# A change to a kernel

A Trainium2 kernel in Tile for eight cores. Each change is traced through the code before it is run; then its result is given, and at the end why.

## The inputs

From the reference program:

~~~python
D_MODEL = 2048
BATCH = 1
SEQ = 256
DEPTH = 1
CHUNK = 64
MIX_WIDTH = D_MODEL
RET_HEADS = 4
RET_DIM = MIX_WIDTH // 2 // RET_HEADS
RET_WIDTH = RET_HEADS * RET_DIM
ATT_Q_HEADS = 16
ATT_KV_HEADS = 2
ATT_GROUP = ATT_Q_HEADS // ATT_KV_HEADS
ATT_DIM = (MIX_WIDTH - RET_WIDTH) // ATT_Q_HEADS
ATT_WIDTH = ATT_Q_HEADS * ATT_DIM
ATT_KV_WIDTH = ATT_KV_HEADS * ATT_DIM
WINDOW = 128
WINDOW_CHUNKS = WINDOW // CHUNK
D_FF = 5632
CONV_WIDTH = 3
RET_ROT_BASE = 10000.0
EPS = 1e-6
IN_WIDTH = 4 * RET_WIDTH + ATT_WIDTH + 2 * ATT_KV_WIDTH
N_MOD = 6
kernel_name = "hybrid_retention_swa_convglu_adaln"
_drawn_inputs = setup_float32
def setup_float32(seed: int = 0) -> dict:
    key = jax.random.key(0)
    ks = jax.random.split(key, 20)
    f32 = jnp.float32
    n = lambda k, shape, s: jax.random.normal(k, shape, f32) * s
    return {
        "x": n(ks[0], (BATCH, SEQ, D_MODEL), 1.0),
        "c": n(ks[1], (BATCH, D_MODEL), 1.0),
        "w_ada": n(ks[2], (DEPTH, D_MODEL, N_MOD * D_MODEL), 0.5 * D_MODEL ** -0.5),
        "b_ada": n(ks[3], (DEPTH, N_MOD * D_MODEL), 0.02),
        "g_mix": 1.0 + n(ks[4], (DEPTH, D_MODEL), 0.05),
        "w_in": n(ks[5], (DEPTH, D_MODEL, IN_WIDTH), D_MODEL ** -0.5),
        "b_in": n(ks[6], (DEPTH, IN_WIDTH), 0.02),
        "sinks": n(ks[7], (DEPTH, ATT_Q_HEADS), 1.0),
        "w_out": n(ks[8], (DEPTH, MIX_WIDTH, D_MODEL), MIX_WIDTH ** -0.5),
        "g_ffn": 1.0 + n(ks[9], (DEPTH, D_MODEL), 0.05),
        "w_up": n(ks[10], (DEPTH, D_MODEL, 2 * D_FF), D_MODEL ** -0.5),
        "w_conv": n(ks[11], (DEPTH, CONV_WIDTH, D_FF), CONV_WIDTH ** -0.5),
        "b_conv": n(ks[12], (DEPTH, D_FF), 0.02),
        "w_down": n(ks[13], (DEPTH, D_FF, D_MODEL), D_FF ** -0.5),
        "w_final_ada": n(ks[14], (D_MODEL, 2 * D_MODEL), 0.5 * D_MODEL ** -0.5),
        "b_final_ada": n(ks[15], (2 * D_MODEL,), 0.02),
        "g_final": 1.0 + n(ks[16], (D_MODEL,), 0.05),
    }
def setup_float32(seed=0):
    import zlib
    import numpy as np
    out = dict(_drawn_inputs(seed))
    spreads = {}
    factors = {'g_mix': 4.289, 'b_in': 6.597, 'sinks': 8.0, 'g_ffn': 3.695, 'b_conv': 8.0}
    for name, (base, spread) in spreads.items():
        noise = np.random.default_rng([zlib.crc32(name.encode()), seed]).standard_normal(out[name].shape)
        drawn = base * np.exp(spread * noise) if base else spread * noise
        out[name] = __import__('jax').numpy.asarray(drawn.astype(out[name].dtype))
    for name, factor in factors.items():
        out[name] = (out[name] * factor).astype(out[name].dtype)
    return out
def setup_inputs():
    return {k: jnp.asarray(v).astype(jnp.bfloat16) for k, v in setup_float32(0).items()}
~~~

## The kernel

This version passes the check below.

~~~python
import contextlib
import numpy as np
import ml_dtypes
import concourse.bass as bass
import concourse.tile as tile
from concourse import mybir
from concourse.kernels.custom_comms.operand import get_peer_info
from concourse.libnrt import ArmIdentity
from concourse.replica_groups import get_cc_xor_peer_info
F32 = mybir.dt.float32
BF = mybir.dt.bfloat16
AF = mybir.ActivationFunctionType
ALU = mybir.AluOpType
AX = mybir.AxisListType
EIGHT = ("core_a", "core_b", "hbm")
EPS = 1e-6
def input_shard_spec():
    return {
        "g_mix": (None, EIGHT),
        "g_ffn": (None, EIGHT),
        "g_final": (EIGHT,),
        "w_out": (None, None, EIGHT),
        "w_conv": (None, None, EIGHT),
        "b_conv": (None, EIGHT),
        "w_down": (None, EIGHT, None),
    }
def _tables():
    bf = ml_dtypes.bfloat16
    t = {}
    pos = np.arange(256, dtype=np.float64)
    freq = 10000.0 ** (-np.linspace(0.0, 1.0, 128))
    ang = freq[:, None] * pos[None, :]
    t["rot"] = np.stack([np.cos(ang), np.sin(ang)], axis=1).astype(bf)
    D = np.zeros((8, 128, 3, 128), np.float32)
    a = np.arange(128)
    for pid in range(8):
        h = pid // 2
        lg = np.log(1.0 - 2.0 ** (-5.0 - h))
        for b, (s0, t0) in enumerate([(0, 0), (0, 128), (128, 128)]):
            s = (s0 + a)[:, None]
            tt = (t0 + a)[None, :]
            ok = (s // 64) <= (tt // 64)
            D[pid, :, b, :] = np.where(ok, np.exp(lg * np.abs(tt - s)) / 16.0, 0.0)
    t["D"] = D.astype(bf)
    sel = np.zeros((8, 128, 128), np.float32)
    for pid in range(8):
        h = pid // 4
        for o in range(128):
            sel[pid, 64 * h + o % 64, o] = 1.0
    t["sel"] = sel.astype(bf)
    t["idb"] = np.eye(128, dtype=np.float32).astype(bf)
    t["idf"] = np.eye(128, dtype=np.float32)
    return t
def kernel(tc, ins, outs):
    nc = tc.nc
    G = [list(range(8))]
    out = outs[0]
    T = _tables()
    dt_rot = nc.inline_tensor(T["rot"], name="t_rot")
    dt_D = nc.inline_tensor(T["D"], name="t_D")
    dt_sel = nc.inline_tensor(T["sel"], name="t_sel")
    dt_idb = nc.inline_tensor(T["idb"], name="t_idb")
    dt_idf = nc.inline_tensor(T["idf"], name="t_idf")
    pid = nc.partition_id()
    p2 = pid % 2
    j = pid // 2
    stack = contextlib.ExitStack()
    stack.enter_context(tc.manual_schedule())
    sb = stack.enter_context(tc.sbuf_pool(name="sb", bufs=1))
    wk = stack.enter_context(tc.sbuf_pool(name="wk", bufs=2))
    adw = stack.enter_context(tc.sbuf_pool(name="adw", bufs=24))
    ps = stack.enter_context(tc.psum_pool(name="ps", bufs=1))
    def bank(shape, name, dt, tag, bufs):
        t = ps.tile([128, 512 * (4 // mybir.dt.size(dt))], dt, name=name, tag=tag, bufs=bufs)
        n = int(np.prod(shape[1:]))
        v = t[0 : shape[0], 0:n]
        return v if len(shape) == 2 else v.rearrange("p (a b) -> p a b", a=shape[1])
    def acc(shape, name, dt=F32):
        return bank(shape, name, dt, "acc", 5)
    def ms(shape, name, dt=F32):
        return bank(shape, name, dt, "ms", 2)
    W = 132
    KT = [128] * 5 + [64]
    own = 256 * pid
    off = [256 * j + 1024 * p2, 4096 + 256 * j - 2048 * p2, 5120 - p2 * (2048 - 256 * j)]
    def agbuf(name):
        return sb.tile([128, 8 * 2 * W], BF, name=name, tag="ag", bufs=8)
    inflight = []
    def wdma(out, in_, depth=4, after=None):
        d = nc.sync.dma_start(out=out, in_=in_)
        if after is not None:
            tc.add_manual_dep(
                d.ins,
                after.ins.name,
                mybir.DependencyInfo(mybir.DependencyClass.Sync, mybir.DependencyReason.DATA),
                reason="an exchange goes first",
            )
        if len(inflight) >= depth:
            tc.add_manual_dep(
                d.ins,
                inflight[-depth].ins.name,
                mybir.DependencyInfo(mybir.DependencyClass.Sync, mybir.DependencyReason.DATA),
                reason="few loads in flight",
            )
        inflight.append(d)
    wdn5 = sb.tile([128, 2048], BF, name="wdn5")
    cT = sb.tile([128, 16], BF, name="cT")
    nc.sync.dma_start(out=cT[:], in_=ins["c"][0, :].rearrange("(p k) -> p k", p=128))
    xr = [agbuf(f"xr{h}") for h in range(2)]
    def x_load(h):
        wdma(out=xr[h][:, 0:2048], in_=ins["x"][0, 128 * h : 128 * h + 128, :])
    idb = sb.tile([128, 128], BF, name="idb")
    nc.scalar.dma_start(out=idb[:], in_=dt_idb[:, :])
    idf = sb.tile([128, 128], F32, name="idf")
    nc.scalar.dma_start(out=idf[:], in_=dt_idf[:, :])
    negh = sb.tile([128, 1], F32, name="negh")
    onesf = sb.tile([128, 128], F32, name="onesf")
    vrow = sb.tile([65, 2560], BF, name="vrow")
    nc.vector.memset(vrow[32:33, 2112:2176], 0.0)
    voff = {}
    cur = {0: 0, 32: 0, 64: 0}
    def vload(name, src, n, a=None, pr=0, eng=None):
        o = cur[pr]
        voff[name] = (pr, o)
        dst = vrow[pr : pr + 1, o : o + n]
        if a is not None:
            dst = dst.rearrange("o (a b) -> o a b", a=a)
        (eng or nc.gpsimd).dma_start(out=dst, in_=src)
        cur[pr] += n
    vload(
        "b_ada", ins["b_ada"][0:1, :].rearrange("o (a b) -> o a b", a=6)[:, :, bass.ds(own, 256)], 1536, 6
    )
    vload("g_mix", ins["g_mix"][0:1, :], 256)
    nc.gpsimd.memset(negh[:], -0.5)
    nc.gpsimd.memset(onesf[:], 1.0)
    gsall = sb.tile([128, 8, 2], F32, name="gsall")
    shall = sb.tile([128, 8, 2], F32, name="shall")
    bufs1 = [agbuf(f"ag{i}") for i in range(6)]
    ss2all = [sb.tile([128, 8, 1], F32, name=f"ss2all{h}") for h in range(2)]
    qx = [sb.tile([128, 2, 128], BF, name=f"qx{h}") for h in range(2)]
    cst1 = contextlib.ExitStack()
    x2p = sb.tile([128, 8, 64], F32, name="x2p")
    x2t = sb.tile([128, 8, 64], F32, name="x2t")
    cc = cst1.enter_context(
        tc.collective(replica_groups=G, shared_outs=[gsall[:], shall[:], *[t[:] for t in (*qx, *ss2all, *bufs1)]], sems=10)
    )
    sems = list(cc.sems)
    for s in range(3):
        vload(f"b_in{s}", ins["b_in"][0:1, bass.ds(off[s], 256)], 256)
    wada = ins["w_ada"][0].rearrange("(p k) n -> p k n", p=128)
    wfin = ins["w_final_ada"].rearrange("(p k) n -> p k n", p=128)
    adaw = {}
    def ada_load(m, between=()):
        adaw[m] = []
        for q in range(4):
            if q < len(between):
                between[q]()
            t = adw.tile([128, 4, 256], BF, name=f"ada{m}_{q}", tag="w2k")
            src, c0 = (wada, m * 2048) if m < 6 else (wfin, (m - 6) * 2048)
            wdma(out=t[:], in_=src[:, 4 * q : 4 * q + 4, bass.ds(c0 + own, 256)])
            adaw[m].append(t)
    rot = sb.tile([128, 2, 256], BF, name="rot")
    Dt = sb.tile([128, 3, 128], BF, name="Dt")
    sel = sb.tile([128, 128], BF, name="sel")
    win = {}
    winv = ins["w_in"][0].rearrange("(k p) n -> p k n", p=128)
    def win_load(s, qs):
        for q in qs:
            t = adw.tile([128, 4, 256], BF, name=f"win{s}_{q}", tag="w2k")
            wdma(out=t[:], in_=winv[:, 4 * q : 4 * q + 4, bass.ds(off[s], 256)], depth=4)
            win[s, q] = t
    sinkr = sb.tile([1, 4], BF, name="sinkr")
    x_load(0)
    x_load(1)
    ada_load(1)
    win_load(0, range(2))
    ada_load(0)
    win_load(0, range(2, 4))
    wdma(out=rot[:], in_=dt_rot[:, :, :])
    win_load(2, range(4))
    wdma(out=sel[:], in_=dt_sel[bass.ds(pid, 1)].rearrange("o p t -> p (o t)"))
    win_load(1, range(4))
    wdma(out=Dt[:], in_=dt_D[bass.ds(pid, 1)].rearrange("o p b t -> p (o b) t"))
    ada_load(2)
    ada_load(4)
    wout = []
    for q in range(4):
        t = adw.tile([128, 4, 256], BF, name=f"wout{q}", tag="w2k")
        wdma(out=t[:], in_=ins["w_out"][0].rearrange("(k p) n -> p k n", p=128)[:, 4 * q : 4 * q + 4, :])
        wout.append(t)
    ada_load(3)
    GW = [384, 320]
    G0 = [0, 384]
    wup = {}
    wupv = ins["w_up"][0].rearrange("(k p) n -> p k n", p=128)
    for g in range(2):
        for q in range(8):
            wup[g, q] = sb.tile([128, 2, 2, GW[g]], BF, name=f"wup{g}_{q}")
    def wup_load(pieces, after=None):
        for g, q, ab in pieces:
            wdma(
                out=wup[g, q][:, :, ab, :],
                in_=wupv[:, 2 * q : 2 * q + 2, bass.ds(5632 * ab + G0[g] + 704 * pid, GW[g])],
                depth=4 if g == 0 else 5,
                after=after,
            )
            after = None
    wpieces = [(g, q, ab) for g in range(2) for q in range(8) for ab in range(2)]
    def gather(dst, src, rep="R p c -> S p R c"):
        r = sems.pop(0)
        inc = cc.remote_dma_broadcast_einops(dst, src, remote_sem=r, repeat=rep)
        cc.wait_inc(r, inc, acquire=[dst])
    def msggather(msg, buf):
        gather(buf[:].bitcast(F32).rearrange("p (r c) -> p r c", r=8), msg[:].rearrange("p c f -> p (c f)").bitcast(F32))
        return buf[:].rearrange("p (r c f) -> p r c f", r=8, c=2)
    def pairsend(h):
        r = sems.pop(0)
        for arm in tc.SwitchCoreId([mybir.EngineType.Pool], n=128):
            peer = get_cc_xor_peer_info(arm.logical, 1)
            cc.remote_dma(
                qx[h][:],
                rq[h][:],
                remote_sem=r,
                pid=peer.peer_pid,
                routing_id=peer.peer_routing_id,
                dma_engine_mask=peer.peer_dma_mask,
            )
        cc.wait_inc(r, peer.peer_dma_mask.bit_count(), acquire=[qx[h][:]])
    TK = [(0, 128), (128, 64), (192, 64)]
    def alltoall(dst, src):
        r = sems.pop(0)
        inc = cc.remote_dma_broadcast_einops(dst, src, remote_sem=r, rearrange="R p S f -> S p R f")
        cc.wait_inc(r, inc, acquire=[dst])
    def halfgather(src, buf):
        dst = buf[:, 0:2048].rearrange("p (r c f) -> p r c f", r=8, c=2)
        gather(dst, src, "R p c f -> S p R c f")
        return dst
    oneb = sb.tile([128, 1], BF, name="oneb")
    nc.vector.memset(oneb[:], 1.0)
    warmt = sb.tile([128, 256], BF, name="warmt")
    nc.vector.memset(warmt[:], 0.0)
    vcol = sb.tile([128, 64], F32, name="vcol")
    nc.vector.memset(vcol[:], 0.0)
    maskl = sb.tile([128, 64], BF, name="maskl")
    maskr = sb.tile([128, 64], BF, name="maskr")
    nc.vector.memset(maskl[:], 0.0)
    nc.vector.memset(maskr[:], 0.0)
    for r in (0, 64):
        nc.vector.memset(maskl[r : r + 1, :], 1.0)
        nc.vector.memset(maskr[r : r + 1, :], -1e30)
    onesb = sb.tile([128, 128], BF, name="onesb")
    nc.vector.memset(onesb[:], 1.0)
    onesrow = sb.tile([1, 128], BF, name="onesrow")
    nc.vector.memset(onesrow[:], 1.0)
    s2t = sb.tile([128, 2, 320], BF, name="s2t")
    glu = sb.tile([128, 6, 256], BF, name="glu")
    warmps = ps.tile([128, 512], F32, name="warmps", tag="warm", bufs=1)
    def warm(n):
        for _ in range(n):
            nc.tensor.matmul(warmps[:, 0:256], warmt[:, 0:128], warmt[:], start=True, stop=True)
    cth = sb.tile([128, 16], F32, name="cth")
    nc.scalar.activation(cth[:], cT[:], AF.Tanh, scale=0.5)
    cact2 = sb.tile([128, 16], F32, name="cact2")
    nc.vector.scalar_tensor_tensor(out=cact2[:], in0=cth[:], scalar=1.0, in1=cT[:], op0=ALU.add, op1=ALU.mult)
    cact = sb.tile([128, 16], BF, name="cact")
    nc.vector.tensor_scalar(out=cact[:], in0=cact2[:], scalar1=0.5, scalar2=None, op0=ALU.mult)
    hT = sb.tile([128, 16, 258], BF, name="hT", tag="hx")
    ss1 = sb.tile([128, 4], F32, name="ss1")
    xo = sb.tile([128, 2, 256], BF, name="xo")
    lo, hi = slice(0, 1024), slice(1024, 2048)
    rr1 = [sb.tile([128, 1], F32, name=f"rr_1{h}") for h in range(2)]
    def x_stats(h):
        x = xr[h][:, 0:2048]
        nc.scalar.activation(wdn5[:, lo], x[:, lo], AF.Square, accum_out=ss1[:, 2 * h : 2 * h + 1])
        nc.vector.tensor_tensor_reduce(
            out=wdn5[:, hi], in0=x[:, hi], in1=x[:, hi], scale=1.0, scalar=0.0, op0=ALU.mult, op1=ALU.add,
            accum_out=ss1[:, 2 * h + 1 : 2 * h + 2],
        )
        nc.scalar.copy(out=xo[:, h, :], in_=xr[h][:, bass.ds(own, 256)])
        v = sb.tile([128, 1], F32, name=f"rv_1{h}")
        nc.vector.tensor_tensor(out=v[:], in0=ss1[:, 2 * h : 2 * h + 1], in1=ss1[:, 2 * h + 1 : 2 * h + 2], op=ALU.add)
        nc.vector.tensor_scalar(out=v[:], in0=v[:], scalar1=1.0 / 2048, scalar2=EPS, op0=ALU.mult, op1=ALU.add)
        nc.gpsimd.tensor_tensor(out=rr1[h][:], in0=v[:], in1=negh[:], op=ALU.pow)
    def x_norm(h):
        x = xr[h][:, 0:2048]
        for s in (lo, hi):
            nc.vector.tensor_scalar(out=x[:, s], in0=x[:, s], scalar1=rr1[h][:], scalar2=None, op0=ALU.mult)
    def x_transpose(h, g):
        px = acc([128, 8, 128], f"px{h}{g}", BF)
        for k in range(8):
            kt = 8 * g + k
            nc.tensor.transpose(px[:, k, :], xr[h][:, 128 * kt : 128 * kt + 128], idb[:])
        cp = nc.scalar.copy if g else nc.vector.tensor_copy
        cp(out=hT[:, 8 * g : 8 * g + 8, 128 * h : 128 * h + 128], in_=px)
    def hscale():
        for k in range(16):
            v = hT[:, k, 0:256]
            gs = gsall[:, k // 2, k % 2 : k % 2 + 1]
            if k % 3 == 2:
                nc.scalar.activation(v, v, AF.Copy, scale=gs)
            else:
                nc.vector.tensor_scalar(out=v, in0=v, scalar1=gs, scalar2=None, op0=ALU.mult)
    warm(10)
    x_stats(0)
    vload("w_conv", ins["w_conv"][0:1].rearrange("o k f -> o (k f)"), 2112, pr=32)
    vload("b_conv", ins["b_conv"][0:1, :], 704, pr=64)
    x_stats(1)
    vload("g_ffn", ins["g_ffn"][0:1, :], 256, pr=64)
    vload("g_fin", ins["g_final"][:].rearrange("(o f) -> o f", o=1), 256, pr=64)
    vload(
        "b_fin",
        ins["b_final_ada"][:].rearrange("(o a b) -> o a b", o=1, a=2)[:, :, bass.ds(own, 256)],
        512,
        2,
        64,
    )
    nc.gpsimd.dma_start(out=sinkr[:], in_=ins["sinks"][0:1, bass.ds(4 * j, 4)])
    x_norm(0)
    x_norm(1)
    base = {0: 0, 32: 20, 64: 38}
    ccur = dict(base)
    pcol = {}
    def col(src, n=128):
        pr, src_ap = src
        c = ccur[pr]
        lc = c - base[pr]
        nc.tensor.matmul(pcol[pr][0:n, lc : lc + 1], src_ap, oneb[pr : pr + 1, 0:1], start=True, stop=True)
        ccur[pr] += 1
        return c
    def vsl(name, o, n=128):
        pr, v = voff[name]
        return pr, vrow[pr : pr + 1, v + o : v + o + n]
    def colcopy(pr, c0, c1):
        nc.vector.tensor_copy(out=vcol[:, c0:c1], in_=pcol[pr][:, c0 - base[pr] : c1 - base[pr]])
    C = {}
    def columns0():
        pcol[0] = ms([128, 20], "pcol0")
        for m in range(6):
            for ct in range(2):
                C["b_ada", m, ct] = col(vsl("b_ada", 256 * m + 128 * ct))
        for ct in range(2):
            C["g_mix", ct] = col(vsl("g_mix", 128 * ct))
        colcopy(0, 0, 14)
    def columns_in():
        pcol[0] = ms([128, 20], "pcoli")
        e = vsl("b_in0", 0, 256)[1].rearrange("o (c two) -> o two c", two=2)
        for eo in range(2):
            C["b_in", 0, eo] = col((0, e[:, eo, :]))
        for s in (1, 2):
            for ct in range(2):
                C["b_in", s, ct] = col(vsl(f"b_in{s}", 128 * ct))
        colcopy(0, 14, 20)
    sinkc = sb.tile([128, 4], F32, name="sinkc")
    nsink = sb.tile([128, 4], F32, name="nsink")
    wsum = sb.tile([128, 6], F32, name="wsum")
    cw = [20, 26, 32]
    def columns1():
        pcol[32] = ms([128, 20], "pcol32")
        for k in range(3):
            for f in range(6):
                C["w_conv", k, f] = col(vsl("w_conv", 704 * k + 128 * f))
        colcopy(32, 20, 38)
        nc.gpsimd.tensor_tensor(out=wsum[:], in0=vcol[:, 20:26], in1=vcol[:, 26:32], op=ALU.add)
        nc.gpsimd.tensor_tensor(out=wsum[:], in0=wsum[:], in1=vcol[:, 32:38], op=ALU.add)
    def columns2():
        pcol[64] = ms([128, 20], "pcol64")
        for f in range(6):
            C["b_conv", f] = col(vsl("b_conv", 128 * f))
        for m in range(2):
            for ct in range(2):
                C["b_ada", 6 + m, ct] = col(vsl("b_fin", 256 * m + 128 * ct))
        for nm in ("g_ffn", "g_fin"):
            for ct in range(2):
                C[nm, ct] = col(vsl(nm, 128 * ct))
        colcopy(64, 38, 52)
        psk = ms([128, 4], "psk")
        nc.tensor.matmul(psk[:], onesrow[:], sinkr[:], start=True, stop=True)
        nc.vector.tensor_copy(out=sinkc[:], in_=psk[:])
        nc.vector.tensor_scalar(out=nsink[:], in0=psk[:], scalar1=-1.0, scalar2=None, op0=ALU.mult)
    mod = sb.tile([128, 16], F32, name="mod")
    def ada(m):
        ada_mod(m, ada_mm(m))
    def ada_mm(m, pm=None, ks=range(16)):
        if pm is None:
            pm = ms([128, 2], f"pm{m}")
        for k in ks:
            for ct in range(2):
                nc.tensor.matmul(
                    pm[:, ct : ct + 1],
                    adaw[m][k // 4][:, k % 4, 128 * ct : 128 * ct + 128],
                    cact[:, k : k + 1],
                    start=k == 0 and ct == 0,
                    stop=k == 15 and ct == 1,
                )
        return pm
    def ada_mod(m, pm):
        c0 = C["b_ada", m, 0]
        nc.vector.tensor_tensor(out=mod[:, 2 * m : 2 * m + 2], in0=pm, in1=vcol[:, c0 : c0 + 2], op=ALU.add)
    def gscale(m, gname):
        t = sb.tile([128, 2], F32, name=f"gs{m}")
        c0 = C[gname, 0]
        nc.vector.scalar_tensor_tensor(
            out=t[:], in0=mod[:, 2 * m : 2 * m + 2], scalar=1.0, in1=vcol[:, c0 : c0 + 2], op0=ALU.add, op1=ALU.mult
        )
        return t
    def rstd_a(ssum, name, scale):
        n = ssum.shape[1]
        v = sb.tile([128, n], F32, name=f"rv_{name}")
        nc.vector.tensor_scalar(out=v[:], in0=ssum, scalar1=scale, scalar2=EPS, op0=ALU.mult, op1=ALU.add)
        r = sb.tile([128, n], F32, name=f"rr_{name}")
        for i in range(n):
            nc.gpsimd.tensor_tensor(out=r[:, i : i + 1], in0=v[:, i : i + 1], in1=negh[:], op=ALU.pow)
        return r
    def rstd_b(r, name, lhs, dst):
        d = wk.tile([128, 2, 128], BF, name=f"rd_{name}", tag="rd")
        nc.vector.tensor_scalar(out=d[:, 0, :], in0=idb[:], scalar1=r, scalar2=None, op0=ALU.mult)
        nc.vector.scalar_tensor_tensor(out=d[:, 1, :], in0=idb[:], scalar=r, in1=d[:, 0, :], op0=ALU.mult, op1=ALU.subtract)
        pb = ms([128, 128], f"pb_{name}")
        for i in range(2):
            nc.tensor.matmul(pb[:], lhs[:], d[:, i, :], start=i == 0, stop=i == 1)
        nc.scalar.copy(out=dst, in_=pb[:])
    columns0()
    warm(16)
    pm1 = ada_mm(1, None, range(8))
    x_transpose(0, 0)
    ada_mm(1, pm1, range(8, 12))
    x_transpose(0, 1)
    ada_mm(1, pm1, range(12, 16))
    ada_mod(1, pm1)
    gs1 = gscale(1, "g_mix")
    gather(gsall[:], gs1[:])
    x_transpose(1, 0)
    x_transpose(1, 1)
    columns_in()
    columns1()
    nc.gpsimd.memset(s2t[:, :, 0:64], 0.0)
    nc.gpsimd.memset(glu[64:128, 5, :], 0.0)
    hscale()
    bias1 = sb.tile([128, 6], F32, name="bias1")
    def proj_banks(s):
        return [acc([128, 257], f"pj{s}{o}") for o in range(2)]
    def wcol(s, k, o):
        w = win[s, k // 4][:, k % 4, :]
        if s == 0:
            return w.rearrange("p (c two) -> p two c", two=2)[:, o, :]
        return w[:, 128 * o : 128 * o + 128]
    def proj(s, ks, pp, n=257):
        for k in ks:
            for o in range(2):
                nc.tensor.matmul(pp[o][:, 0:n], wcol(s, k, o), hT[:, k, 0:n], start=k == 0, stop=k == 15)
    def proj_sh(s):
        psh = ms([128, 2], f"psh{s}")
        for k in range(16):
            for o in range(2):
                nc.tensor.matmul(
                    psh[:, o : o + 1], wcol(s, k, o), hT[:, k, 256:257], start=k == 0 and o == 0, stop=k == 15 and o == 1
                )
        proj_bias(s, psh)
    def proj_bias(s, src):
        c0 = C["b_in", s, 0]
        nc.vector.tensor_tensor(out=bias1[:, 2 * s : 2 * s + 2], in0=src, in1=vcol[:, c0 : c0 + 2], op=ALU.add)
    def proj_ev(s, pp):
        c0 = C["b_in", s, 0]
        b = bias1[:, 2 * s : 2 * s + 2]
        dst = s1t[:, :, 0:256] if s == 1 else s2t[:, :, 64:320]
        for o in range(2):
            nc.vector.tensor_tensor(out=b[:, o : o + 1], in0=pp[o][:, 256:257], in1=vcol[:, c0 + o : c0 + o + 1], op=ALU.add)
        nc.vector.tensor_scalar(out=dst[:, 0, :], in0=pp[0][:, 0:256], scalar1=b[:, 0:1], scalar2=None, op0=ALU.add)
        nc.scalar.activation(dst[:, 1, :], pp[1][:, 0:256], AF.Identity, bias=b[:, 1:2])
    def rb_b(rb, n):
        return rb[:].unsqueeze(1).to_broadcast([128, n, 128])
    rq = [sb.tile([128, 2, 128], BF, name=f"rq{h}") for h in range(2)]
    def seg0(h, p):
        tok = slice(128 * h, 128 * h + 128)
        ua = wk.tile([128, 2, 128], F32, name=f"ua{h}", tag="ua")
        ub = wk.tile([128, 2, 128], F32, name=f"ub{h}", tag="ub")
        for u, z in ((ua, 0), (ub, 1)):
            for o in range(2):
                nc.vector.scalar_tensor_tensor(
                    out=u[:, o, :], in0=p[o][:, tok], scalar=bias1[:, o : o + 1], in1=rot[:, o ^ z, tok], op0=ALU.add, op1=ALU.mult
                )
        nc.vector.tensor_tensor(out=rq[h][:, 0, :], in0=ua[:, 0, :], in1=ua[:, 1, :], op=ALU.subtract)
        nc.vector.tensor_tensor(out=rq[h][:, 1, :], in0=ub[:, 0, :], in1=ub[:, 1, :], op=ALU.add)
    s1t = sb.tile([128, 2, 256], BF, name="s1t")
    warm(4)
    p0 = proj_banks(0)
    proj(0, range(8), p0, 256)
    ada(0)
    gather(shall[:], mod[:, 0:2])
    proj(0, range(8, 16), p0, 256)
    xT = sb.tile([128, 2, 256], BF, name="xT")
    nc.gpsimd.memset(wdn5[64:128, :], 0.0)
    nc.vector.tensor_copy(out=hT[:, :, 256], in_=shall[:].rearrange("p r c -> p (r c)"))
    proj_sh(0)
    columns2()
    pp2 = proj_banks(2)
    proj(2, range(16), pp2)
    seg0(0, p0)
    pairsend(0)
    seg0(1, p0)
    pairsend(1)
    p1 = proj_banks(1)
    proj(1, range(6), p1)
    proj_ev(2, pp2)
    vn = sb.tile([128, 2, 256], BF, name="vn")
    kd = sb.tile([128, 320], BF, name="kd")
    vw = sb.tile([128, 4, 64], BF, name="vw")
    both = [sb.tile([128, 2, 2, 128], BF, name=f"both{h}") for h in range(2)]
    mixm = [sb.tile([128, 2, 128], BF, name=f"mixm{h}") for h in range(2)]
    S, st, po, pro, pss = {}, {}, {}, {}, {}
    wk2 = {}
    def wt(shape, dt, name, h):
        t = wk.tile(shape, dt, name=f"{name}{h}", tag=name)
        wk2[name, h] = t
        return t
    gg = [sb.tile([128, 2, 128], F32, name=f"gg{h}") for h in range(2)]
    def att_common():
        pk = ms([128, 320], "pk")
        nc.tensor.matmul(pk[:], sel[:], s2t[:, 0, :], start=True, stop=True)
        nc.scalar.copy(out=kd[:], in_=pk[:])
        pv = ms([128, 4, 64], "pvw")
        for c_ in range(4):
            nc.tensor.matmul(pv[:, c_, :], s2t[:, 1, 64 * c_ : 64 * c_ + 128], sel[:, 0:64], start=True, stop=True)
        nc.vector.tensor_copy(out=vw[:], in_=pv[:])
    def ret_gate(h):
        g = s2t[:, :, 64 + 128 * h : 192 + 128 * h]
        tg = wk.tile([128, 2, 128], BF, name=f"tg{h}", tag="tg")
        nc.scalar.activation(tg[:], g, AF.Tanh, scale=0.5)
        nc.vector.scalar_tensor_tensor(out=gg[h][:], in0=tg[:], scalar=1.0, in1=g, op0=ALU.add, op1=ALU.mult)
    def ret_scores():
        pst = acc([128, 3, 128], "pst")
        for i, (sblk, h) in enumerate([(0, 0), (0, 1), (1, 1)]):
            for eo in range(2):
                nc.tensor.matmul(
                    pst[:, i, :],
                    rq[sblk][:, eo, :],
                    qx[h][:, eo, :],
                    start=eo == 0,
                    stop=eo == 1,
                )
        st[0] = pst
    def ret_decay():
        t = sb.tile([128, 3, 128], BF, name="STt")
        nc.vector.tensor_tensor(out=t[:], in0=st[0][:], in1=Dt[:], op=ALU.mult)
        st[0] = t
    def att_scores(h):
        S[h] = [acc([128, 2, 128], f"S{h}{hb}") for hb in range(2)]
        for ct in range(2):
            for hb in range(2):
                rows = slice(64 * hb, 64 * hb + 64)
                for cc_ in range(2):
                    c_ = 2 * h + cc_
                    masked = c_ == 0
                    nc.tensor.matmul(
                        S[h][hb][64 * cc_ : 64 * cc_ + 64, ct, :],
                        s1t[rows, ct, 64 * c_ : 64 * c_ + 64],
                        kd[rows, 64 * c_ : 64 * c_ + 128],
                        start=True,
                        stop=not masked,
                    )
                    if masked:
                        nc.tensor.matmul(S[h][hb][0:64, ct, 0:64], maskl[rows, :], maskr[rows, :], start=False, stop=True)
    def vnat(h):
        tok = slice(128 * h, 128 * h + 128)
        pvn = ms([128, 256], f"pvn{h}", BF)
        for ct in range(2):
            nc.tensor.transpose(pvn[:, 128 * ct : 128 * ct + 128], s1t[:, ct, tok], idb[:])
        nc.scalar.copy(out=vn[:, h, :], in_=pvn[:])
    def att_max(h):
        mx = wt([128, 2, 2], F32, "mx", h)
        for hb in range(2):
            nc.vector.tensor_reduce(out=mx[:, :, hb], in_=S[h][hb][:], axis=AX.X, op=ALU.max)
        ngm = wt([128, 4], F32, "ngm", h)
        nc.vector.scalar_tensor_tensor(
            out=ngm[:], in0=mx[:].rearrange("p a b -> p (a b)"), scalar=-0.125, in1=nsink[:], op0=ALU.mult, op1=ALU.min
        )
        es = wt([128, 4], F32, "es", h)
        nc.vector.tensor_tensor(out=es[:], in0=sinkc[:], in1=ngm[:], op=ALU.add)
    def att_exp(h):
        P = wt([128, 4, 128], BF, "P", h)
        den = wt([128, 4], F32, "den", h)
        ngm, es = wk2["ngm", h], wk2["es", h]
        nc.scalar.activation(es[:], es[:], AF.Exp)
        for hh in range(4):
            nc.scalar.activation(
                P[:, hh, :], S[h][hh % 2][:, hh // 2, :], AF.Exp, scale=0.125, bias=ngm[:, hh : hh + 1], accum_out=den[:, hh : hh + 1]
            )
    def att_den(h):
        den, es = wk2["den", h], wk2["es", h]
        nc.vector.tensor_tensor(out=den[:], in0=den[:], in1=es[:], op=ALU.add)
        rden = wt([128, 4], F32, "rden", h)
        nc.vector.reciprocal(rden[:], den[:])
    def att_norm(h, hs=range(4)):
        P, rden = wk2["P", h], wk2["rden", h]
        for hh in hs:
            nc.vector.tensor_scalar(out=P[:, hh, :], in0=P[:, hh, :], scalar1=rden[:, hh : hh + 1], scalar2=None, op0=ALU.mult)
    def att_tr(h):
        P = wk2["P", h]
        pT = ms([128, 4, 128], f"pT{h}", BF)
        for hh in range(4):
            nc.tensor.transpose(pT[:, hh, :], P[:, hh, :], idb[:])
        wk2["pT", h] = pT
    def att_trcp(h):
        PT = wt([128, 4, 128], BF, "PT", h)
        nc.vector.tensor_copy(out=PT[:], in_=wk2["pT", h])
    def att_pv(h):
        PT = wk2["PT", h]
        po = acc([128, 2, 128], f"po{h}")
        for hh in range(4):
            for cc_ in range(2):
                hb = hh % 2
                nc.tensor.matmul(
                    po[64 * hb : 64 * hb + 64, hh // 2, 64 * cc_ : 64 * cc_ + 64],
                    vw[:, 2 * h + cc_, :],
                    PT[:, hh, 64 * cc_ : 64 * cc_ + 64],
                    start=True,
                    stop=True,
                )
        nc.scalar.copy(out=both[h][:, 0], in_=po[:])
    ssr = sb.tile([128, 2], F32, name="ssr")
    def ret_out(h):
        if h == 0:
            pro[0] = acc([128, 2, 256], "pro")
        p = pro[0][:, h, :]
        blocks = [(0, 0)] if h == 0 else [(0, 1), (1, 2)]
        for i, (sblk, b) in enumerate(blocks):
            nc.tensor.matmul(p, st[0][:, b, :], vn[:, sblk, :], start=i == 0, stop=i == len(blocks) - 1)
    def ret_sq(h):
        p = pro[0][:, h, :]
        sq = wk.tile([128, 256], BF, name=f"rsq{h}", tag="rsq")
        nc.scalar.activation(sq[:], p, AF.Square, accum_out=ssr[:, h : h + 1])
    def ret_norm(h):
        v = sb.tile([128, 1], F32, name=f"rov{h}")
        r = sb.tile([128, 1], F32, name=f"ror{h}")
        nc.vector.tensor_scalar(out=v[:], in0=ssr[:, h : h + 1], scalar1=4.0 / 256, scalar2=4.0 * EPS, op0=ALU.mult, op1=ALU.add)
        nc.gpsimd.tensor_tensor(out=r[:], in0=v[:], in1=negh[:], op=ALU.pow)
        wk2["r", h] = r
    def ret_on(h):
        att_pv(h)
        on = wk.tile([128, 256], BF, name=f"on{h}", tag="on")
        nc.vector.tensor_scalar(out=on[:], in0=pro[0][:, h, :], scalar1=wk2["r", h][:], scalar2=None, op0=ALU.mult)
        p = ms([128, 2, 128], f"pon{h}", BF)
        for ct in range(2):
            nc.tensor.transpose(p[:, ct, :], on[:, 128 * ct : 128 * ct + 128], idb[:])
        wk2["pon", h] = p
    def ret_fin(h):
        nc.vector.tensor_tensor(out=both[h][:, 1], in0=wk2["pon", h], in1=gg[h][:], op=ALU.mult)
    mixop = {}
    def mixsend(h):
        mixop[h] = nc.vector.tensor_copy(out=mixm[h][:], in_=both[h][:, bass.ds(p2, 1)].rearrange("p o c t -> p (o c) t"))
        return halfgather(mixm[h][:], bufs1[2 + h])
    x2 = sb.tile([128, 2, 256], F32, name="x2")
    m2 = [None, None]
    msg2 = [sb.tile([128, 2, W], BF, name=f"msg2_{h}") for h in range(2)]
    for h in range(2):
        nc.gpsimd.memset(msg2[h][:, :, 128:W], 0.0)
    def wup_mm(h, g, ks=range(16), banks=None):
        N = 129 if h == 0 else 128
        nb = 3 if g == 0 else 2
        pa, pb = banks or (acc([128, 3, W], f"pa{h}{g}"), acc([128, 3, W], f"pbb{h}{g}"))
        for k in ks:
            w = wup[g, k // 2]
            r = m2[h][:, k // 2, k % 2, 0:N]
            for i in range(3):
                l = w[:, k % 2, 0, 128 * i : 128 * i + 128] if (g == 0 or i < 2) else wtail[:, k, :]
                nc.tensor.matmul(pa[:, i, 0:N], l, r, start=k == 0 and i == 0, stop=k == 15 and i == 2)
                if i < nb:
                    nc.tensor.matmul(
                        pb[:, i, 0:N], w[:, k % 2, 1, 128 * i : 128 * i + 128], r, start=k == 0 and i == 0, stop=k == 15 and i == nb - 1
                    )
        return pa, pb
    def xscale(h, gs2):
        t = wk.tile([128, 2, 128], F32, name=f"xts{h}", tag="ua")
        for ct in range(2):
            nc.scalar.activation(t[:, ct, :], pxo[:, ct, 128 * h : 128 * h + 128], AF.Copy, scale=gs2[:, ct : ct + 1])
        return t
    def outproj(h, mixall, xts):
        tok = slice(128 * h, 128 * h + 128)
        msg = msg2[h]
        ps_ = [acc([128, 128], f"pw{h}{o}") for o in range(2)]
        for o in range(2):
            for i in range(16):
                R, ct = i // 2, i % 2
                k = (R // 2) * 2 + ct + (0 if R % 2 else 8)
                nc.tensor.matmul(ps_[o], wout[k // 4][:, k % 4, 128 * o : 128 * o + 128], mixall[:, R, ct, :], start=i == 0, stop=i == 15)
            mixop[2 + h] = nc.vector.scalar_tensor_tensor(
                out=msg[:, o, 0:128], in0=ps_[o], scalar=gtgs[:, o : o + 1], in1=xts[:, o, :], op0=ALU.mult, op1=ALU.add
            )
        m2[h] = msggather(msg, bufs1[4 + h])
        sq = wk.tile([128, 2, 128], BF, name=f"sq2{h}", tag="rsq2")
        for ct in range(2):
            nc.vector.scalar_tensor_tensor(
                out=x2[:, ct, tok], in0=ps_[ct], scalar=mod[:, 4 + ct : 5 + ct], in1=xT[:, ct, tok], op0=ALU.mult, op1=ALU.add
            )
            nc.scalar.activation(sq[:, ct, :], x2[:, ct, tok], AF.Square)
        return sq
    def sumsq2(h, sq):
        pss = ms([128, 1], f"pss2{h}")
        for ct in range(2):
            nc.tensor.matmul(pss[:], sq[:, ct, :], oneb[:], start=ct == 0, stop=ct == 1)
        ss = sb.tile([128, 1], F32, name=f"ss2{h}")
        nc.vector.tensor_copy(out=ss[:], in_=pss[:])
        gather(ss2all[h][:], ss[:])
    def step(*gens):
        for g in gens:
            next(g, None)
    att_common()
    ret_gate(0)
    ret_gate(1)
    proj(1, range(6, 16), p1)
    ret_scores()
    proj_ev(1, p1)
    att_scores(0)
    vnat(0)
    ret_decay()
    vnat(1)
    att_max(0)
    att_scores(1)
    ret_out(0)
    ret_out(1)
    att_exp(0)
    ret_sq(0)
    att_max(1)
    warm(4)
    ada_mm(2, warmps[:, 256:258])
    ada_mm(4, warmps[:, 260:262])
    pxo = ms([128, 2, 256], "pxo", BF)
    for h in range(2):
        for ct in range(2):
            nc.tensor.transpose(pxo[:, ct, 128 * h : 128 * h + 128], xo[:, h, 128 * ct : 128 * ct + 128], idb[:])
    ret_sq(1)
    att_exp(1)
    att_den(0)
    att_norm(0, (0, 1))
    ret_norm(0)
    att_norm(0, (2, 3))
    ret_norm(1)
    warm(3)
    att_tr(0)
    att_trcp(0)
    warm(4)
    ret_on(0)
    att_den(1)
    att_norm(1, (0, 1))
    ret_fin(0)
    mixA = mixsend(0)
    wup_load(wpieces[0:2], mixop[0])
    att_norm(1, (2, 3))
    warm(4)
    att_tr(1)
    ada_mod(2, warmps[:, 256:258])
    ada_mod(4, warmps[:, 260:262])
    warm(2)
    att_trcp(1)
    ret_on(1)
    gs2 = gscale(4, "g_ffn")
    gtgs = sb.tile([128, 2], F32, name="gtgs")
    nc.vector.tensor_tensor(out=gtgs[:], in0=gs2[:], in1=mod[:, 4:6], op=ALU.mult)
    ret_fin(1)
    mixB = mixsend(1)
    wup_load(wpieces[2:5], mixop[1])
    warm(2)
    ada_mm(3, warmps[:, 264:266])
    warm(2)
    ada_mod(3, warmps[:, 264:266])
    nc.vector.tensor_copy(out=msg2[0][:, :, 128], in_=mod[:, 6:8])
    xts0 = xscale(0, gs2)
    nc.scalar.copy(out=xT[:], in_=pxo[:])
    xts1 = xscale(1, gs2)
    silu1 = sb.tile([128, 1], F32, name="silu1")
    nc.scalar.activation(silu1[:], negh[:], AF.Silu)
    sqA = outproj(0, mixA, xts0)
    wup_load(wpieces[5:], mixop[2])
    wdn = {}
    for hh in range(2):
        for k in range(6):
            src = ins["w_down"][0, 128 * k : 128 * k + KT[k], 1024 * hh : 1024 * hh + 1024]
            if k == 5:
                wdma(out=wdn5[0:64, 1024 * hh : 1024 * hh + 1024], in_=src)
                wdn[k, hh] = wdn5[:, 1024 * hh : 1024 * hh + 1024]
            else:
                t = adw.tile([128, 4, 256], BF, name=f"wdn{k}_{hh}", tag="w2k")
                v = t[:].rearrange("p a b -> p (a b)")
                wdma(out=v, in_=src)
                wdn[k, hh] = v
    ada_load(5)
    ada_load(7)
    ada_load(6)
    sqB = outproj(1, mixB, xts1)
    sumsq2(0, sqA)
    banks0 = wup_mm(0, 0, range(8))
    sumsq2(1, sqB)
    x2pv = x2p[:].rearrange("p s (c t) -> p c s t", c=2)
    for t0, n in TK:
        a = t0 // 8
        for ct in range(2):
            nc.vector.tensor_copy(
                out=x2pv[:, ct, :, a : a + n // 8], in_=x2[:, ct, t0 : t0 + n].rearrange("p (s t) -> p s t", s=8)
            )
    cst1.close()
    wtail = sb.tile([128, 16, 128], BF, name="wtail", tag="hx", padded_shape=[128, 16, 258])
    abuf = sb.tile([128, 6, 258], BF, name="abuf")
    biasu = sb.tile([128, 12], F32, name="biasu")
    cst = sb.tile([128, 6], F32, name="cst")
    rb2 = [sb.tile([128, 128], F32, name=f"rb2_{h}") for h in range(2)]
    def late_views():
        pt_, rt_, yt_ = [[agbuf(f"{nm}{h}") for h in range(2)] for nm in ("part", "red", "yall")]
        def cut3(t, r):
            v = [t[0][:, 0:2048], t[1][:, 0:1024], t[1][:, 1024:2048]]
            return [a.rearrange("p (r f) -> p r f", r=8) for a in v]
        part, red = cut3(pt_, 8), cut3(rt_, 8)
        yall = [
            yt_[0][:, 0:2048].rearrange("p (r c) -> p r c", r=8),
            yt_[1][0:64, 0:2048].rearrange("p (r c) -> p r c", r=8),
            agbuf("yall2")[0:64, 0:2048].rearrange("p (r c) -> p r c", r=8),
        ]
        return part, yall, red
    def wup_ev(h, g, pa, pb):
        tok = slice(128 * h, 128 * h + 128)
        nb = 3 if g == 0 else 2
        f0 = 3 * g
        if h == 0:
            nc.vector.tensor_copy(out=biasu[:, f0 : f0 + nb], in_=pa[:, 0:nb, 128])
            nc.vector.tensor_copy(out=biasu[:, 6 + f0 : 6 + f0 + nb], in_=pb[:, 0:nb, 128])
            if g == 1:
                nc.vector.tensor_copy(out=biasu[0:64, 5:6], in_=pa[0:64, 2, 128:129])
                nc.vector.tensor_copy(out=biasu[0:64, 11:12], in_=pa[64:128, 2, 128:129])
            for pr, fs in [(128, slice(f0, f0 + 3))] if g == 0 else [(128, slice(3, 5)), (64, slice(5, 6))]:
                nc.vector.tensor_tensor(out=cst[0:pr, fs], in0=biasu[0:pr, fs], in1=wsum[0:pr, fs], op=ALU.mult)
                nc.vector.tensor_tensor(out=cst[0:pr, fs], in0=cst[0:pr, fs], in1=vcol[0:pr, 38 + fs.start : 38 + fs.stop], op=ALU.add)
                for z in range(2):
                    nc.vector.tensor_scalar(out=abuf[0:pr, fs, z], in0=biasu[0:pr, fs], scalar1=-1.0, scalar2=None, op0=ALU.mult)
        rb = rb2[h]
        bb = wk.tile([128, 3, 128], F32, name=f"bb{h}{g}", tag="bb")
        at = slice(2 + 128 * h, 130 + 128 * h)
        nc.vector.tensor_tensor(out=abuf[:, f0 : f0 + nb, at], in0=pa[:, 0:nb, 0:128], in1=rb_b(rb, nb), op=ALU.mult)
        if g == 1:
            nc.vector.tensor_tensor(out=abuf[0:64, 5, at], in0=pa[0:64, 2, 0:128], in1=rb[0:64, :], op=ALU.mult)
            nc.vector.tensor_tensor(out=bb[0:64, 2, :], in0=pa[64:128, 2, 0:128], in1=rb[64:128, :], op=ALU.mult)
        nc.vector.tensor_tensor(out=bb[:, 0:nb, :], in0=pb[:, 0:nb, 0:128], in1=rb_b(rb, nb), op=ALU.mult)
        cv = wk.tile([128, 3, 128], F32, name=f"cv{h}{g}", tag="cv")
        a0 = 128 * h
        for i in range(3):
            f, pr = f0 + i, KT[f0 + i]
            nc.scalar.activation(
                cv[0:pr, i, :],
                abuf[0:pr, f, a0 + 2 : a0 + 130],
                AF.Identity,
                scale=vcol[0:pr, cw[2] + f : cw[2] + f + 1],
                bias=cst[0:pr, f : f + 1],
            )
        for i in range(3):
            f, pr = f0 + i, KT[f0 + i]
            for k in (1, 0):
                nc.vector.scalar_tensor_tensor(
                    out=cv[0:pr, i, :],
                    in0=abuf[0:pr, f, a0 + k : a0 + k + 128],
                    scalar=vcol[0:pr, cw[k] + f : cw[k] + f + 1],
                    in1=cv[0:pr, i, :],
                    op0=ALU.mult,
                    op1=ALU.add,
                )
            nc.scalar.activation(cv[0:pr, i, :], cv[0:pr, i, :], AF.Silu)
        for i in range(3):
            f, pr = f0 + i, KT[f0 + i]
            nc.vector.scalar_tensor_tensor(
                out=glu[0:pr, f, tok], in0=bb[0:pr, i, :], scalar=biasu[0:pr, 6 + f : 7 + f], in1=cv[0:pr, i, :], op0=ALU.add, op1=ALU.mult
            )
    tmask = sb.tile([128, 16], F32, name="tmask")
    nc.vector.tensor_reduce(out=tmask[:], in_=idf[:].rearrange("p (t a) -> p t a", a=8), axis=AX.X, op=ALU.add)
    def rstd2(h):
        s = wk.tile([128, 1], F32, name=f"sm_2{h}", tag="sm")
        nc.vector.tensor_reduce(out=s[:], in_=ss2all[h][:].rearrange("p r o -> p (r o)"), axis=AX.X, op=ALU.add)
        return rstd_a(s[:], f"2{h}", 1.0 / 2048)
    ra = rstd2(0)
    banks1 = wup_mm(1, 0, range(8))
    rbb = rstd2(1)
    wup_mm(0, 0, range(8, 16), banks0)
    rstd_b(ra[:], "20", onesb, rb2[0][:])
    rstd_b(rbb[:], "21", onesb, rb2[1][:])
    wup_ev(0, 0, *banks0)
    for q in range(8):
        nc.gpsimd.tensor_copy(out=wtail[:, 2 * q : 2 * q + 2, :].rearrange("p k (a f) -> p k a f", a=2), in_=wup[1, q][:, :, :, 256:320])
    wup_mm(1, 0, range(8, 16), banks1)
    wup_ev(1, 0, *banks1)
    pab = wup_mm(0, 1)
    wup_ev(0, 1, *pab)
    pab = wup_mm(1, 1)
    wup_ev(1, 1, *pab)
    part, yall, red = late_views()
    hgall = sb.tile([128, 8, 2], F32, name="hgall")
    fmall = sb.tile([128, 8, 4], F32, name="fmall")
    fm = sb.tile([128, 4], F32, name="fm")
    cst2 = contextlib.ExitStack()
    cc = cst2.enter_context(tc.collective(replica_groups=G, shared_outs=[*yall, *red, hgall[:], fmall[:], x2t[:]], sems=9))
    sems = list(cc.sems)
    alltoall(x2t[:], x2p[:])
    def wdown(c, qd):
        t0, n = TK[c]
        p = acc([128, 4, n], f"pd{c}{qd}")
        early = c == 0 and qd == 0
        order = [(i, k) for k in range(6) for i in range(4)] if early else [(i, k) for i in range(4) for k in range(6)]
        for i, k in order:
            o = 4 * qd + i
            nc.tensor.matmul(
                p[:, i, :],
                wdn[k, o // 8][:, 128 * (o % 8) : 128 * (o % 8) + 128],
                glu[:, k, t0 : t0 + n],
                start=k == 0 and (not early or i == 0),
                stop=k == 5 and (not early or i == 3),
            )
        src = p[:].rearrange("p o (s t) -> p o s t", s=8)
        dst = part[c].rearrange("p s (o t) -> p o s t", o=16)[:, 4 * qd : 4 * qd + 4]
        if c == 2:
            h4 = hgall[:, 2 * qd : 2 * qd + 2, :].rearrange("p r c -> p (r c)")
            if qd < 3:
                for i in range(4):
                    nc.scalar.activation(dst[:, i], src[:, i], AF.Copy, scale=h4[:, i : i + 1])
                return
            nc.vector.tensor_tensor(
                out=dst, in0=src, in1=h4.unsqueeze(2).unsqueeze(3).to_broadcast([128, 4, 8, n // 8]), op=ALU.mult
            )
        else:
            cp = nc.vector.tensor_copy if qd % 2 == 0 and c else nc.scalar.copy
            cp(out=dst, in_=src)
    fsb = sb.tile([128, 256], F32, name="fsb")
    def fshift():
        fb = wk.tile([128, 3, 128], F32, name="fb", tag="cv")
        src = fmall[:, :, 2:4]
        for e in range(2):
            nc.gpsimd.tensor_copy(
                out=fb[:, e, :].rearrange("p (t a) -> p t a", a=8), in_=src[:, :, e].unsqueeze(1).to_broadcast([128, 16, 8])
            )
        yield
        pf = acc([128, 2, 128], "pf")
        for e in range(2):
            nc.tensor.matmul(pf[:, e, :], fb[:, e, :], idf[:], start=True, stop=True)
        nc.scalar.copy(out=fsb[:], in_=pf[:].rearrange("p e c -> p (e c)"))
    yop = {}
    def final(c):
        t0, n = TK[c]
        n8 = n // 8
        x3 = sb.tile([128, 16, n8], F32, name=f"x3{c}")[:]
        x3s = sb.tile([128, 2, n], BF, name=f"x3s{c}")
        sq = sb.tile([128, 16, n8], BF, name=f"sq3{c}")
        junk = sb.tile([n, 16, n8], BF, name=f"junk{c}")
        x2v = x2t[:].rearrange("p r (c t) -> p (r c) t", c=2)[:, :, t0 // 8 : t0 // 8 + n8]
        if c < 2:
            rs = wk.tile([128, 3, 128], F32, name=f"rs{c}", tag="cv")[:].rearrange("p a b -> p (a b)")[:, 0 : 2 * n]
            nc.vector.tensor_reduce(out=rs, in_=red[c].rearrange("p r f -> p f r"), axis=AX.X, op=ALU.add)
            yield
            rs = rs.rearrange("p (o t) -> p o t", o=16)
            hgb = hgall[:].rearrange("p r c -> p (r c)").unsqueeze(2).to_broadcast([128, 16, n8])
            nc.vector.tensor_tensor(out=x3, in0=rs, in1=hgb, op=ALU.mult)
            nc.vector.tensor_tensor(out=x3, in0=x3, in1=x2v, op=ALU.add)
        else:
            x3 = acc([128, 16, n8], f"pr{c}")
            p = x3.rearrange("p o t -> p (o t)")
            nc.tensor.matmul(x3, idf[:], x2v, start=True, stop=False)
            yield
            for R in range(8):
                nc.tensor.matmul(p, idb[:], red[c][:, R, :], start=False, stop=R == 7)
        yield
        nc.scalar.activation(sq[:], x3, AF.Square)
        yield
        gsb = fmall[:, :, 0:2].rearrange("p a e -> p e a").unsqueeze(2).to_broadcast([128, 2, n8, 8])
        nc.vector.tensor_tensor(
            out=x3s[:].rearrange("p e (t a) -> p e t a", a=8),
            in0=x3.rearrange("p (a e) t -> p e t a", e=2),
            in1=gsb,
            op=ALU.mult,
        )
        yield
        pss = ms([n, 16, n8], f"pss3{c}")
        nc.tensor.matmul(pss.rearrange("p o t -> p (o t)"), onesb[:, 0:n], sq[:].rearrange("p o t -> p (o t)"), start=True, stop=True)
        pt = ms([n, 256], f"pt3{c}", BF)
        for e in range(2):
            nc.tensor.transpose(pt[:, 128 * e : 128 * e + 128], x3s[:, e, :], idb[:])
        yield
        sm = sb.tile([n, 1], F32, name=f"sm3{c}")
        nc.vector.tensor_tensor_reduce(
            out=junk[:],
            in0=pss,
            in1=tmask[0:n, 0:n8].unsqueeze(1).to_broadcast([n, 16, n8]),
            scale=1.0 / 2048,
            scalar=EPS,
            op0=ALU.mult,
            op1=ALU.add,
            accum_out=sm[:],
        )
        nc.gpsimd.tensor_tensor(out=sm[:], in0=sm[:], in1=negh[0:n, :], op=ALU.pow)
        yield
        y = sb.tile([n, 256], BF, name=f"y{c}")
        yop[c] = nc.vector.scalar_tensor_tensor(out=y[:], in0=pt, scalar=sm[:], in1=fsb[0:n, :], op0=ALU.mult, op1=ALU.add)
        gather(yall[c], y[:])
        yield
        d = nc.sync.dma_start(
            out=out[0, t0 : t0 + n, :].rearrange("(r t) (a f) -> (t a) r f", t=n8, a=8), in_=yall[c]
        )
        if c == 0:
            tc.add_manual_dep(
                d.ins,
                yop[2].ins.name,
                mybir.DependencyInfo(mybir.DependencyClass.Sync, mybir.DependencyReason.DATA),
                reason="the last exchange goes first",
            )
    f0, f1, f2, fs = final(0), final(1), final(2), fshift()
    for qd in range(4):
        wdown(0, qd)
    alltoall(red[0], part[0])
    ada(5)
    gather(hgall[:], mod[:, 10:12])
    for qd in range(4):
        wdown(1, qd)
    alltoall(red[1], part[1])
    step(f0)
    ada(7)
    ada(6)
    gs3 = gscale(7, "g_fin")
    nc.vector.tensor_copy(out=fm[:, 0:2], in_=gs3[:])
    nc.vector.tensor_copy(out=fm[:, 2:4], in_=mod[:, 12:14])
    gather(fmall[:], fm[:])
    step(f0)
    wdown(2, 0)
    wdown(2, 1)
    step(f0, f1, fs, f0)
    wdown(2, 2)
    wdown(2, 3)
    alltoall(red[2], part[2])
    step(f0, fs, f2, f0, f1, f1, f1, f0, f1, f1, f1)
    for _ in range(6):
        step(f2)
    step(f0, f1, f2)
    cst2.close()
    stack.close()
~~~

## The check

Each version is built for the chip and then run in the instruction-level simulator with its race detector on. The run must end, and the outputs must be finite and agree with the reference within bounds. A version can fail by a data race, a semaphore race, a deadlock, NaN or inf, wrong values, a read of memory that it has not written, or a refusal by the build. The simulator fills memory that was never written with NaN and refuses most reads of bytes that still belong to an earlier tile. Tile gives a tile its slot at its first write; tiles of one tag take their slots in the order in which the code first writes them, while other ready work may be reordered; a deadlock over slots is found when the kernel is built.

## Change 1, to the kernel above

~~~diff
--- before.py
+++ after.py
@@ -889,10 +889,10 @@
     wup_ev(1, 1, *pab)
     part, yall, red = late_views()
     hgall = sb.tile([128, 8, 2], F32, name="hgall")
-    fmall = sb.tile([128, 8, 4], F32, name="fmall")
-    fm = sb.tile([128, 4], F32, name="fm")
+    fgall = sb.tile([128, 8, 2], F32, name="fgall")
+    fsall = sb.tile([128, 8, 2], F32, name="fsall")
     cst2 = contextlib.ExitStack()
-    cc = cst2.enter_context(tc.collective(replica_groups=G, shared_outs=[*yall, *red, hgall[:], fmall[:], x2t[:]], sems=9))
+    cc = cst2.enter_context(tc.collective(replica_groups=G, shared_outs=[*yall, *red, hgall[:], fgall[:], fsall[:], x2t[:]], sems=10))
     sems = list(cc.sems)
     alltoall(x2t[:], x2p[:])
     def wdown(c, qd):
@@ -926,7 +926,7 @@
     fsb = sb.tile([128, 256], F32, name="fsb")
     def fshift():
         fb = wk.tile([128, 3, 128], F32, name="fb", tag="cv")
-        src = fmall[:, :, 2:4]
+        src = fsall
         for e in range(2):
             nc.gpsimd.tensor_copy(
                 out=fb[:, e, :].rearrange("p (t a) -> p t a", a=8), in_=src[:, :, e].unsqueeze(1).to_broadcast([128, 16, 8])
@@ -936,7 +936,6 @@
         for e in range(2):
             nc.tensor.matmul(pf[:, e, :], fb[:, e, :], idf[:], start=True, stop=True)
         nc.scalar.copy(out=fsb[:], in_=pf[:].rearrange("p e c -> p (e c)"))
-    yop = {}
     def final(c):
         t0, n = TK[c]
         n8 = n // 8
@@ -963,7 +962,7 @@
         yield
         nc.scalar.activation(sq[:], x3, AF.Square)
         yield
-        gsb = fmall[:, :, 0:2].rearrange("p a e -> p e a").unsqueeze(2).to_broadcast([128, 2, n8, 8])
+        gsb = fgall[:].rearrange("p a e -> p e a").unsqueeze(2).to_broadcast([128, 2, n8, 8])
         nc.vector.tensor_tensor(
             out=x3s[:].rearrange("p e (t a) -> p e t a", a=8),
             in0=x3.rearrange("p (a e) t -> p e t a", e=2),
@@ -991,19 +990,10 @@
         nc.gpsimd.tensor_tensor(out=sm[:], in0=sm[:], in1=negh[0:n, :], op=ALU.pow)
         yield
         y = sb.tile([n, 256], BF, name=f"y{c}")
-        yop[c] = nc.vector.scalar_tensor_tensor(out=y[:], in0=pt, scalar=sm[:], in1=fsb[0:n, :], op0=ALU.mult, op1=ALU.add)
+        nc.vector.scalar_tensor_tensor(out=y[:], in0=pt, scalar=sm[:], in1=fsb[0:n, :], op0=ALU.mult, op1=ALU.add)
         gather(yall[c], y[:])
         yield
-        d = nc.sync.dma_start(
-            out=out[0, t0 : t0 + n, :].rearrange("(r t) (a f) -> (t a) r f", t=n8, a=8), in_=yall[c]
-        )
-        if c == 0:
-            tc.add_manual_dep(
-                d.ins,
-                yop[2].ins.name,
-                mybir.DependencyInfo(mybir.DependencyClass.Sync, mybir.DependencyReason.DATA),
-                reason="the last exchange goes first",
-            )
+        nc.sync.dma_start(out=out[0, t0 : t0 + n, :].rearrange("(r t) (a f) -> (t a) r f", t=n8, a=8), in_=yall[c])
     f0, f1, f2, fs = final(0), final(1), final(2), fshift()
     for qd in range(4):
         wdown(0, qd)
@@ -1015,21 +1005,21 @@
     alltoall(red[1], part[1])
     step(f0)
     ada(7)
-    ada(6)
     gs3 = gscale(7, "g_fin")
-    nc.vector.tensor_copy(out=fm[:, 0:2], in_=gs3[:])
-    nc.vector.tensor_copy(out=fm[:, 2:4], in_=mod[:, 12:14])
-    gather(fmall[:], fm[:])
+    gather(fgall[:], gs3[:])
     step(f0)
     wdown(2, 0)
     wdown(2, 1)
-    step(f0, f1, fs, f0)
+    step(f0, f1)
     wdown(2, 2)
     wdown(2, 3)
     alltoall(red[2], part[2])
-    step(f0, fs, f2, f0, f1, f1, f1, f0, f1, f1, f1)
-    for _ in range(6):
-        step(f2)
+    ada(6)
+    gather(fsall[:], mod[:, 12:14])
+    step(f0, f1, f1, f0, f2, f0, f1, f1, f1)
+    step(fs, f2, fs)
+    step(f2, f2, f2, f2)
+    step(f0, f1, f2)
     step(f0, f1, f2)
     cst2.close()
     stack.close()
~~~

### Trace

1. The diff, hunk by hunk.
 - `fmall` and `fm` become `fgall` and `fsall` ([128, 8, 2] F32 each). Both join `shared_outs`, and `sems` goes from 9 to 10.
 - `fshift` takes `src = fsall` instead of `fmall[:, :, 2:4]`. It touches `fb` (tag "cv"), `pf` (tag "acc") and `fsb`.
 - `yop` is removed.
 - `gsb` reads `fgall`.
 - The output DMA for c=0 loses its manual dependency on `yop[2]`.
 - `ada(6)` and the shift gather move behind `alltoall(red[2], part[2])`, and the two `fm` copies go. The steps of `f0`, `f1`, `f2` and `fs` get a new order, touching tags "ms" (2 slots), "acc" (5) and "cv" (2).

2. Are ten semaphores enough? Each call pops one, in this order: `x2t`, `red[0]`, `hgall`, `red[1]`, `fgall`, `red[2]`, `fsall`, and three `gather(yall[c], y[:])`. That makes 10 pops from a list of 10. `cst1` also took 10 and is closed before this point. The count matches.

3. Do the new buffers have writers before their readers? `gather(fgall[:], gs3[:])` sends a [128, 2] F32 tile that `gscale(7, "g_fin")` wrote. `gather(fsall[:], mod[:, 12:14])` sends the columns that `ada_mod(6, ...)` writes just before. `wait_inc(..., acquire=[dst])` makes the destination readable afterwards. `gsb` in `f0` segment 4 follows the `fgall` gather. `src[:, :, e]` yields [128, 8], `unsqueeze(1)` yields [128, 1, 8], broadcast to [128, 16, 8], as the old slice did. The `fb` copy runs on GpSimd from SBUF to SBUF, which is legal. The columns keep their meaning: scale before, shift now in `fsall`.

4. Is every generator run to its end? `final` has seven yields, so eight segments: 1 reduce (or the `x2v` matmul for c=2), 2 `x3`, 3 square, 4 `x3s`, 5 `pss` and `pt`, 6 `sm`, 7 `y` and the gather, 8 the output DMA. `fshift` has two segments. The new calls give:
 - `f0`: s1, s2, then s3 with `f1` s1.
 - The long step: `f0` s4, `f1` s2, `f1` s3, `f0` s5, `f2` s1, `f0` s6, `f1` s4, `f1` s5, `f1` s6.
 - `step(fs, f2, fs)`: `fs` s1, `f2` s2, `fs` s2.
 - `f2` s3, s4, s5, s6.
 - `step(f0, f1, f2)`: s7 of each, then s8 of each.
 All three reach s8, and `fsb` is written (`fs` s2) in the text before any s7 reads it.

5. Tag "cv", 2 slots: first writes are `rs0` (f0 s1), `rs1` (f1 s1), `fb` (fs s1). `fb` needs the slot of `rs0`, last read in f0 s2, which lies earlier. No blockage arises.

6. Tag "acc", 5 slots: after the four `pd2*` tiles come `pr2` (f2 s1) and `pf` (fs s2). The `pd` tiles are read by their evacuations inside `wdown`, and `pr2` is held until f2 s4. There is room for `pf`.

7. Tag "ms", 2 slots: can every tile get one? `ms` passes `bufs=2`, and `pm7` and `pm6` are read by their `ada_mod` before the long step. In f0 s5:
 `pss = ms([n, 16, n8], f"pss3{c}")` and `pt = ms([n, 256], f"pt3{c}", BF)`.
 Both slots are now full. `pss30` is last read in f0 s6 by the `tensor_tensor_reduce`, so that slot frees. `pt30` is read only by
 `nc.vector.scalar_tensor_tensor(out=y[:], in0=pt, scalar=sm[:], in1=fsb[0:n, :], ...)`
 in f0 s7.
 Now f1 s5 runs: `pss31` takes the slot of `pss30`. `pt31` needs the slot of `pt30`, whose last reader is f0 s7. In the new order f0 s7 stands in `step(f0, f1, f2)`, after f1 s5, f1 s6, `fs` s2 and f2 s5. In the former order f0 s7 stood before f1 s5 and f1 s7 before f2 s5, so each `pt` was free before the next.

8. Does something let f0 s7 run while the `pt31` transpose waits? f0 s7 on VectorE needs `fsb`. `fsb` is written by a ScalarE copy of `pf`, and `pf` is written by the two matmuls of `fs` s2 on TensorE. Those matmuls stand behind the `pt31` transposes in TensorE's stream, and the kernel runs under `tc.manual_schedule()`, so the written order is the engine's order. The Trainium skill's TensorE page says only LDWEIGHTS is pulled ahead; MATMULs stay in program order, and a transpose is a MATMUL. The cycle is: `pt31` transpose waits for the release of `pt30`; the release waits for `y0`; `y0` waits for `fsb`; `fsb` waits for `pf`; `pf` waits behind the `pt31` transpose.

9. Is VectorE blocked as well, apart from `fsb`? f2 s4 and the f2 s6 reduce stand ahead of `y0` in its stream. f2 s6 reads `pss32`, and `pss32` and `pt32` need "ms" slots while `pt30` and `pt31` are both held until their s7. Four tiles `pt30`, `pt31`, `pss32`, `pt32` would be wanted from two slots before any s7. This second blockage is independent of `fsb` and holds in the written order too.

10. Could free reordering escape? If the scheduler were free to hoist `pf`, the copy and `y0` ahead of `pt31`, the tiles could pass one at a time. The manual schedule points against that, and this remains the only way out.

11. The removed `yop[2]` dependency: it only delayed output DMAs, the c=0 one and what stands behind it in the `nc.sync` queue. `yall[0]` is still acquired by its gather's wait and read by the s8 DMA after it. Dropping the dependency loses no data ordering.

12. Weighing: buffers, shapes, semaphores, "cv" and "acc" close. The "ms" slots do not: `pt30` is kept across f1 s5 and f2 s5 with only two slots, and its release lies behind the instructions that wait for it. This is certain in the written order and is met while slots are assigned, before any value is computed. The forecast is a deadlock over the PSUM slots, found at the build.

Verdict before the run: it deadlocks (chance of passing: 5 in 100).

### Result

The version deadlocked.

~~~text
concourse.bass_interp.DeadlockException: Deadlock detected!
Tile pss32_2479 (needed by I-2480, InstMatmult from kernel.py::974) is waiting for a slot of tag 'ms' of pool 'ps' (bufs=2); all of that tag's slots are held by pt30_2441, pt31_2456.
If the tiles on a line above must be live at the same time, raise bufs= for their tag or give some of them another tag.
Core 0, ins I-2482, InstMatmult from kernel.py::977 deadlocked waiting for instruction I-2480, InstMatmult from kernel.py::974 to start in instruction I-2482
Core 0, ins I-2483, InstMatmult from kernel.py::977 deadlocked waiting for instruction I-2480, InstMatmult from kernel.py::974 to start in instruction I-2483
Core 0, ins I-2483, InstMatmult from kernel.py::977 deadlocked waiting for instruction I-2482, InstMatmult from kernel.py::977 to start in instruction I-2483
Core 0, ins I-2485, InstCustomDveAnt from kernel.py::980 deadlocked waiting for instruction I-2480, InstMatmult from kernel.py::974 to complete in instruction I-2485
Core 0, ins I-2486, InstTensorTensor from kernel.py::990 deadlocked waiting for instruction I-2485, InstCustomDveAnt from kernel.py::980 to complete in instruction I-2486
Core 0, ins I-2488, InstTensorScalarPtr from kernel.py::993 deadlocked waiting for instruction I-2485, InstCustomDveAnt from kernel.py::980 to start in instruction I-2488
Core 0, ins I-2489, InstRemoteDMABroadcastHostgenTriggerAnt from kernel.py::211 deadlocked waiting for instruction I-2488, InstTensorScalarPtr from kernel.py::993 to complete in instruction I-2489
Core 0, ins I-2489, InstRemoteDMABroadcastHostgenTriggerAnt from kernel.py::211 deadlocked waiting for instruction I-2486, InstTensorTensor from kernel.py::990 to start in instruction I-2489
Core 0, ins I-2490, InstRemoteWaitInc from kernel.py::212 deadlocked waiting for instruction I-2489, InstRemoteDMABroadcastHostgenTriggerAnt from kernel.py::211 to complete in instruction I-2490
Core 0, ins I-2492, InstTensorScala
~~~

## Trying a fix

Step 9 found it: I-2480 waits for `pss32`'s slot in 'ms', whose two slots `pt30` and `pt31` hold. VectorE's I-2485 and I-2486 wait behind it. A repair must put segment 7 of `f0` and `f1` after `fs` and before segment 5 of `f2`.

~~~diff
--- before.py
+++ after.py
@@ -1019,6 +1019,5 @@
     step(f0, f1, f1, f0, f2, f0, f1, f1, f1)
     step(fs, f2, fs)
-    step(f2, f2, f2, f2)
-    step(f0, f1, f2)
+    step(f2, f2, f0, f1, f2, f2, f2)
     step(f0, f1, f2)
     cst2.close()
~~~

`y0` and `y1` now read `pt30` and `pt31` once `fs` has written `fsb`, so both slots are released before `pss32` and `pt32` want them. All three generators still reach segment 8, and the ten semaphores are unchanged. The new risk is that VectorE now waits for `fsall` before segment 6 of `f2`; every core has sent that gather earlier in its text, so no cycle appears. A race first reached by a completed run remains possible. Chance of passing: 90 in 100.

The patched version passed the check.

The patched version passed, so the written order cures the fault for the check; it was not run on a chip. The late shift gather stays. No overlap with the wait for `fsall` is given up, and the risk that the try calls new is not new. In both orders the `pf` matmuls of `fs`, which need `fsall`, stand ahead of `f2`'s segment 5 in TensorE's stream, and its segment 6 reads what segment 5 writes. In the cause, "VectorE's I-2485 and I-2486" is wrong: I-2486 is `nc.gpsimd.tensor_tensor`, on GpSimd. "A repair must" is too strong: the message also offers another tag.

## Why change 1 failed

The deciding rule is in the code: a tag has as many live tiles as `bufs`, and in `return bank(shape, name, dt, "ms", 2)` that is two. The manual schedule keeps each engine's written order, so the tiles that hold all slots of a tag must not all have their last reader behind an instruction that waits for the next tile of that tag. Here `y0` and `y1`, the last readers of `pt30` and `pt31`, stood on VectorE behind the reduce that reads `pss32`. Before the change each `pt` was read by its own segment 7 before the next generator reached segment 5.

On a chip. The build stops while the instructions are being ordered, so no program exists and nothing reaches a chip.

The trace in hindsight. The outcome was right, but the cause put first was wrong; step 9 holds the real one. Step 7, "`pt31` needs the slot of `pt30`", is false: the reduce of `f1`'s segment 6 reads `pss31` and not `pt31`, so `pt31` can take the slot of `pss31`. The message shows both `pt` tiles holding slots. Step 8, "`pt31` transpose waits for the release of `pt30`", falls with it, and so does its circle through `fsb` and `pf`. The result settles the doubt of step 10: no reordering got the tiles through. The patched version removes step 9's blockage by moving segment 7 of `f0` and `f1` ahead of `f2`'s segment 5.

To carry over. When interleaved generator steps are reordered, list for each tag the tiles whose last reader has moved later, and check whether an instruction that must wait for the next tile of that tag stands ahead of those readers on their engine. A tile may take any slot of its tag that frees, so test every holder before naming the blocked one.
